# A change to a kernel

A Trainium2 kernel in raw Bass. Each change is traced through the code before it is run; then its result is given, and at the end why.

## The inputs

From the reference program:

~~~python
D_MODEL = 2048
BATCH = 1
SEQ = 256
DEPTH = 1
CHUNK = 64
Q_BLOCK = 128
ROPE_THETA = 10000.0
EPS = 1e-6
MIX_WIDTH = D_MODEL
HEAD_DIM = 128
A_WIDTH = MIX_WIDTH // 2
B_WIDTH = MIX_WIDTH - A_WIDTH
A_HEADS = A_WIDTH // HEAD_DIM
B_HEADS = B_WIDTH // HEAD_DIM
IDX_HEADS = 16
IDX_DIM = 64
TOPK_MAX = 256
SPLITS = (A_WIDTH, A_WIDTH, A_WIDTH, A_WIDTH, IDX_HEADS * IDX_DIM, IDX_DIM, IDX_HEADS,
          B_WIDTH, B_WIDTH, B_WIDTH, B_WIDTH)
N_IN = sum(SPLITS)
DEPTH_2 = 2
N_A = DEPTH_2 // 2
N_B = DEPTH_2 - N_A
POOL_WINDOWS = (2, 4, 8, 16)
N_POOL_GROUPS = len(POOL_WINDOWS)
POOL_GROUP = D_MODEL // N_POOL_GROUPS
N_DIFF_HEADS = D_MODEL // 256
DIFF_HEAD_DIM = D_MODEL // N_DIFF_HEADS // 2
V_HEAD_DIM = 2 * DIFF_HEAD_DIM
ROT_DIM = DIFF_HEAD_DIM // 4
ROPE_THETA_2 = 500000.0
D_FF = -(-8 * D_MODEL // (3 * 256)) * 256
_drawn_inputs = setup_inputs
def setup_inputs(seed=0):
    out = dict(first_inputs(seed))
    for name, value in second_inputs(seed + 1).items():
        if name != "x":
            out[name + "_2"] = value
    return out
def setup_inputs(seed=0):
    import zlib
    import numpy as np
    out = dict(_drawn_inputs(seed))
    spreads = {}
    factors = {'norm_g': 6.629,
     'q_norm_g': 8.0,
     'k_norm_g': 8.0,
     'idx_k_norm_g': 8.0,
     'hgrn_lb_logits': 8.0,
     'hgrn_norm_g': 27.035,
     'lambda_k1_2': 200.0,
     'lambda_k2_2': 200.0,
     'norm_mix_pre_2': 8.0,
     'norm_mix_post_2': 8.0,
     'norm_ffn_pre_2': 6.196,
     'norm_ffn_post_2': 8.0,
     'pool_scale_2': 6.328,
     'kv_norm_2': 8.0,
     'subln_gain_2': 38.973,
     'lambda_q1_2': 8.0}
    for name, (base, spread) in spreads.items():
        noise = np.random.default_rng([zlib.crc32(name.encode()), seed]).standard_normal(out[name].shape)
        drawn = base * np.exp(spread * noise) if base else spread * noise
        out[name] = jnp.asarray(drawn.astype(out[name].dtype))
    for name, factor in factors.items():
        out[name] = (out[name] * factor).astype(out[name].dtype)
    return out
~~~

## The kernel

This version passes the check below. Parts that the changes do not touch are left out, as marked.

~~~python
import numpy as np
import concourse.bass as bass
from concourse import mybir
F32 = mybir.dt.float32
F32R = mybir.dt.float32r
I32 = mybir.dt.int32
ALU = mybir.AluOpType
ACT = mybir.ActivationFunctionType
AX = mybir.AxisListType
P = 128
D = 2048
KT = D // P
T = 256
TT = T // P
HALF = 512
GW = 2 * HALF
# ... lines 17 to 19 left out
HEADS, HD = 8, 128
# ... lines 21 to 25 left out
FG = FF // HALF
# ... lines 27 to 34 left out
RING = 5
# ... lines 36 to 64 left out
class Stage:
    def __init__(self, name, groups, slabs, kt, halves, width, tiles, src, lhs, cols=SLAB, gain=None, k0=0):
        self.name, self.groups, self.slabs, self.kt = name, groups, slabs, kt
        self.halves, self.width, self.tiles = halves, width, tiles
        self.src = src
        self.lhs = lhs
        self.cols = cols
# ... lines 72 to 77 left out
def build(nc, t_in, out):
# ... lines 79 to 82 left out
    sem = nc.alloc_semaphore
    RAW0, HI0, X0, A0, G0, S0 = 0, 40, 72, 88, 120, 208
    raw = at("raw", [P, RING, SLAB], RAW0)
    lo = at("lo", [P, RING, SLAB], RAW0, F32R)
# ... lines 87 to 89 left out
    h_parts = at("h", [P, TT, 2, KT, P], A0, F32R)
    h_hi, h_lo = h_parts[:, :, 0], h_parts[:, :, 1]
    m_a = at("m_a", [P, TT, 2 * D], A0)
    gain_a = at("gain_a", [P, D], A0 + 24)
    g_hi = at("g_hi", [P, FT, T], G0, F32R)
    g_lo = at("g_lo", [P, FT, T], G0 + 44, F32R)
    proj = at("proj", [P, 9, TT, SEG], G0)
    I_Q, A_Q, A_K, A_V, A_G, R_F, R_Q, R_I, R_G = 0, 1, 2, 3, 4, 5, 6, 0, 8
# ... lines 98 to 103 stand in the diff
    shift_a, scale_a = at("shift_a", [P, GW], slot(8)), at("scale_a", [P, GW], slot(8) + 4)
    ada_sum = [shift_a, scale_a, tmp1, tmp2, gate[:, 0:GW], gate[:, GW:D]]
    ang = at("ang", [P, 4, TT * 96], X1)
    ada_raw = [at("ada_raw0", [P, SLAB], X0), at("ada_raw1", [P, SLAB], X1), at("ada_raw2", [P, SLAB], slot(8))]
    early_raw = [at(f"early_raw{i}", [P, SLAB], slot(1 + i)) for i in range(4)]
# ... lines 109 to 149 left out
    kv = at("kv", [P, 4, TT, GW], G0)
# ... lines 151 to 155 left out
    ho = at("ho", [P, TT, 2, KT // 2, P], G0 + 32, F32R)
# ... lines 157 to 165 left out
    gcols = at("gcols", [P, 8, KT], S0 + 0.5)
    gated = at("gated", [P, TT, HALF], S0 + 1)
    h_raw = at("h_raw", [P, 4, T], S0 + 1)
# ... lines 169 to 175 left out
    ones = at("ones", [P, P], S0 + 6.5)
    rows2 = at("rows2", [2 * KT, P], S0 + 7)
    rstd, c_col, lb_col = stats[:, 12:14], at("c_col", [P, KT], S0 + 6.3125), at("lb_col", [P, 2 * HEADS], S0 + 6.375)
    gs, sh = at("gs", [P, KT], S0 + 6.4375), at("sh", [P, KT], S0 + 7.5)
# ... lines 180 to 187 left out
    acc = nc.alloc_psum_tensor("acc", [P, 4, HALF], F32)
    wk = nc.alloc_psum_tensor("wk", [P, 4, HALF], F32)
    def wide(w, cols0, s0=0):
        def src(g, s, part):
            k = 2 * (s0 + s) + part
            return w[k * P:(k + 1) * P, cols0[g]:cols0[g] + GW], (part * GW, (part + 1) * GW), None
        return src
    def in_turn(n, col0=0):
        return [col0 + GW * g for g in range(n)]
# ... lines 197 to 206 left out
    def pool_src(g, s, part):
        v = t_in["w_pool_2"][0, 2 * g + s].rearrange("(k p) n -> p k n", p=P)
        return v[:, 2 * part:2 * part + 2, :], (part * 2 * HALF, (part + 1) * 2 * HALF), HALF
    def ffn_src(l):
        vs = [t_in[n][l].rearrange("(s k p) (g n) -> s g p k n", p=P, n=HALF, k=2)
              for n in ("w_ffn_gate_2", "w_ffn_up_2")]
        return lambda g, s, part: (vs[part][s, g], (part * HALF, None), "part")
# ... lines 214 to 217 left out
    def heads_out(k, t):
        return (ho_hi[:, t, k, :], ho_lo[:, t, k, :]) if k < KT // 2 else h(k, t)
    S = Stage
    st_first = S("first", 6, 4, 2, 2, HALF, 2, wide(w_in, FIRST), h)
    st_second = S("second", 6, 4, 2, 2, HALF, 2, wide(w_in, FIRST, 4), h, k0=KT // 2)
    st_small = S("small", 1, 2, 8, 1, SMALL, 1, small_src, h, cols=8 * SMALL)
    st_rest = S("rest", 3, 8, 2, 2, HALF, 2, wide(w_in, REST), h)
    st_out = S("out", 2, 8, 2, 2, HALF, 2, wide(t_in["w_out"][0], in_turn(2)), h)
    st_pool = S("pool", 2, 2, 4, 2, HALF, 2, pool_src, h, gain=N_POOL)
    st_gu = [S(f"gu{l}", FG, 8, 2, 2, HALF, 2, ffn_src(l), h, gain=(N_FFN0, N_FFN1)[l]) for l in range(2)]
    st_down = [S(f"down{l}", 2, FT // 2, 2, 2, HALF, 2, wide(t_in["w_ffn_down_2"][l], in_turn(2)), gt) for l in range(2)]
    st_k = S("k", 2, 8, 2, 2, HALF, 2, wide(t_in["w_kv_2"], in_turn(2)), h, gain=N_KV)
    st_v = S("v", 2, 8, 2, 2, HALF, 2, wide(t_in["w_kv_2"], in_turn(2, D)), h, gain=N_KV)
    st_q = S("q", 2, 8, 2, 2, HALF, 2, wide(t_in["w_q_2"][0], in_turn(2)), h, gain=N_Q)
    st_o = S("o", 2, 8, 2, 2, HALF, 2, wide(t_in["w_o_2"][0], in_turn(2)), heads_out)
# ... lines 233 to 235 left out
    for st in (st_rest, st_out, st_pool, st_gu[0], st_down[0], st_k, st_q, st_v, st_o, st_gu[1], st_down[1]):
        slabs += [(st, g, s) for g in range(st.groups) for s in range(st.slabs)]
    number = {(st.name, g, s): m for m, (st, g, s) in enumerate(slabs)}
    N_SLABS = len(slabs)
# ... lines 240 to 246 stand in the diff
    def ada_until(m):
        gates = sum(t <= m for t in GATE_AT)
        if m == 0:
            return N_RING + 1
        return N_MOD + gates if gates else min(N_START + max(0, 16 * (m - 1) // 18), N_MOD)
    def place(m):
        return N_RING + m
# ... lines 254 to 256 left out
    def ada_slot(a):
        if a < N_START:
            return raw[:, a % RING] if a < N_RING else early_raw[a - N_RING]
        return ada_raw[(a - N_START) % 3] if a < N_MOD else gate_raw[GATE_IN[a - N_MOD]]
    def added(a):
        return 2 * (a - sum(p < a for p in PE_ADA))
    use, done_no = {}, {}
# ... lines 264 to 275 left out
    raw_landed = [sem(f"raw_landed{r}") for r in range(RING)]
    early_landed = [sem(f"early_landed{i}") for i in range(4)]
# ... lines 278 to 280 left out
    ada_added, ada_turned, mod_ready = sem("ada_added"), sem("ada_turned"), sem("mod_ready")
# ... lines 282 to 287 left out
        sem(n) for n in ("consts_in", "rows_in", "gains_in", "x_in", "pos_in", "bc_in", "phase_in"))
    m_gained = sem("m_gained")
    gate_b_in, pool_in, post0_in, diff_in, post1_in = (
        sem(n) for n in ("gate_b_in", "pool_in", "post0_in", "diff_in", "post1_in"))
    vec_step, pool_step = sem("vec_step"), sem("pool_step")
    i_turned, small_turned, ik_squares, ik_turned = (
        sem(n) for n in ("i_turned", "small_turned", "ik_squares", "ik_turned"))
    head_squares, head_turned, heads_scaled, k_scaled, small_out = (
        sem(n) for n in ("head_squares", "head_turned", "heads_scaled", "k_scaled", "small_out"))
    rows_turned, cols_out, c_silu = sem("rows_turned"), sem("cols_out"), sem("c_silu")
    x0_squares, rstd0_ready = sem("x0_squares"), sem("rstd0_ready")
    angles_ready, tables_ready = sem("angles_ready"), sem("tables_ready")
    gate_summed, gate_ready = sem("gate_summed"), sem("gate_ready")
    x_squares, xn_ready, x_ready = sem("x_squares"), sem("xn_ready"), sem("x_ready")
    x_half, x_back = sem("x_half"), sem("x_back")
    m_rstd_ready = sem("m_rstd_ready")
# ... lines 304 to 309 stand in the diff
    stored = sem("stored")
    lb_ready, lb_exp, lb_out, ag_silu = sem("lb_ready"), sem("lb_exp"), sem("lb_out"), sem("ag_silu")
    a_turned, a_out_act, a_out_vec = sem("a_turned"), sem("a_out_act"), sem("a_out_vec")
    i_scored, i_relu, i_summed = sem("i_scored"), sem("i_relu"), sem("i_summed")
    a_scored, a_masked, a_max, a_exp = sem("a_scored"), sem("a_masked"), sem("a_max"), sem("a_exp")
    a_pturned, a_pT, a_summed, a_mixed = sem("a_pturned"), sem("a_pT"), sem("a_summed"), sem("a_mixed")
    r_turned, r_act, r_forget, r_keep, r_log = (
        sem(n) for n in ("r_turned", "r_act", "r_forget", "r_keep", "r_log"))
# ... lines 318 to 330 left out
    turn_no = {"first": 0, "second": 0, "small": 0, "rest": 0, "out": 1, "pool": 2, "gu0": 3, "k": 4, "q": 4, "v": 4,
# ... lines 332 to 336 left out
    def h_done(j):
        return KT + 8 * (j - 1)
# ... lines 339 to 343 left out
    T_LB, T_COLS, T_TURN, T_TABLES, T_GAINS = 5, 20, 21, 23, 25
# ... lines 345 to 351 left out
    K_FILLS, Q_FILLS, SCORES, TURNS, NORMS = 10, 1, 3, 5, 13
    D_VALUES_AT = {11: (0, 1), 12: (2,), 13: (3,)}
    def fills_at(stage, n):
        first = (K_FILLS, Q_FILLS)[stage]
        each = (2, 4)[stage]
        return range(8 * stage + each * (n - first), 8 * stage + each * (n - first + 1)) if 0 <= n - first < 8 // each else ()
    HEAD_BLOCKS = ((0, 0), (1, 0), (1, 1))
    def pool_sum(pool, step, src, dst):
        w = src.shape[-1]
        while w > 1:
            w //= 2
            o = src[:, :, 0:w] if w > 1 else dst.unsqueeze(2)
            step(pool.tensor_tensor(o, src[:, :, 0:w], src[:, :, w:2 * w], ALU.add))
# ... lines 365 to 383 left out
    def ada_part(a, part):
        k, c = 2 * (a % 8) + part, ADA_COLS[a // 8]
        return ada_w[k * P:(k + 1) * P, c:c + GW], ada_slot(a)[:, part * GW:(part + 1) * GW]
    block = nc.Block()
    block.__enter__()
    @block.sync
    def _(sp):
# ... lines 391 to 394 left out
        sp.dma_start(rows2[0:KT, :], t_in["c"][0].rearrange("(k p) -> k p", p=P)).then_inc(rows_in, 16)
        sp.dma_start(rows2[KT:2 * KT, :], t_in["hgrn_lb_logits"].rearrange("a (k p) -> (a k) p", p=P)).then_inc(rows_in, 16)
        def wait_summed(a):
            if a in PE_ADA:
                sp.wait_ge(ada_taken, PE_ADA.index(a) + 1)
            else:
                sp.wait_ge(ada_added, added(a + 1))
        for a in range(N_RING):
            if a >= RING:
                wait_summed(a - RING)
            for part in range(2):
                src, dst = ada_part(a, part)
                sp.dma_start(dst, src).then_inc(raw_landed[a % RING], 16)
        def early(first, last):
            for a in range(first, last):
                for part in range(2):
                    src, dst = ada_part(a, part)
                    sp.dma_start(dst, src).then_inc(early_landed[a - N_RING], 16)
        early(N_RING, N_RING + 1)
        for m in range(N_SLABS):
# ... lines 415 to 418 left out
            if m < RING:
                wait_summed(place(m) - RING)
            else:
                sp.wait_ge(slab_used, m - RING + 1)
            for part in range(2):
# ... lines 424 to 430 left out
                sp.dma_start(dst, src).then_inc(raw_landed[r], 16)
# ... lines 432 to 438 left out
    def _(pe):
        def product(st, g, s, tokens=range(TT), between=None):
# ... lines 441 to 446 left out
            if st is st_small:
                pe.wait_ge(h_ready, k_end)
# ... lines 449 to 458 left out
            for t in tokens:
                if st.lhs is not gt:
                    pe.wait_ge(h_ready, h_needed(st, k_end, t))
                for n in ([s] if st is st_pool else range(st.halves)):
                    b = st.bank(t, n)
                    if m == 0:
                        pe.wait_ge(mod_ready, (1, 2, 4, 4)[b])
# ... lines 466 to 468 left out
                    for kk in range(st.kt):
# ... lines 470 to 473 left out
                        if st is st_pool:
                            k, first, last, a = (2 * g + s) * 4 + kk, kk == 0, kk == 3, kk * HALF
                        else:
                            k, a = st.k(s, kk), (kk * st.halves + n) * st.width
                            first, last = s == 0 and kk == 0, s == st.slabs - 1 and kk == st.kt - 1
                        c = slice(a, a + st.width)
                        l_hi, l_lo = st.lhs(k, t)
                        pe.matmul(o, l_hi, w_hi[:, c], start=first, stop=False)
                        pe.matmul(o, l_hi, w_lo[:, c], start=False, stop=False)
                        mm = pe.matmul(o, l_lo, w_hi[:, c], start=False, stop=last)
# ... lines 484 to 486 left out
                    elif last:
# ... lines 488 to 492 left out
        def turner(j, block_of, ready):
            def turn(i):
                t, q = FILLS_OF[j][i]
                ready(t, q)
                if i >= 4:
                    pe.wait_ge(h_ready, h_done(j) + i - 3)
                for kk in range(4):
                    ins = pe.transpose(wk[:, i % 4, kk * P:(kk + 1) * P], block_of(4 * q + kk, t), ident[:])
                ins.then_inc(turned, 1)
# ... lines 502 to 521 left out
        def turns(turn, first, last):
            def fill():
                for i in range(first, last):
                    turn(i)
            return fill
        def in_pairs(turn, first, last):
            left = list(range(first, last))
# ... lines 529 to 532 left out
        def skewed_end(st, g, between, ahead=2):
            last = range(st.slabs - ahead, st.slabs)
            for s in last:
                product(st, g, s, (0,))
            for s in last:
                product(st, g, s, (1,), between if s == last[-1] else None)
        def skewed_start(st, turn, turned=2):
            product(st, 0, 0, (0,))
            product(st, 0, 1, (0,))
            turns(turn, turned, 4)()
# ... lines 543 to 550 left out
        def xn0_block(k, t):
            return xn0[:, t, k * P:(k + 1) * P]
        pe.wait_ge(consts_in, 16)
        pe.wait_ge(rows_in, 16 * 2)
        pe.transpose(acc[:, 1, 0:2 * KT], rows2[:], ident[0:2 * KT, 0:2 * KT]).then_inc(rows_turned, 1)
        pe.wait_ge(gains_in, 16 * 7)
        pe.transpose(acc[:, 0, 0:P], rows[:], ident[:]).then_inc(rows_turned, 1)
        def ada_columns(block, cols):
            pe.wait_ge(ada_added, added(8 * (block + 1)))
            for k in range(GW // P):
                ins = pe.matmul(cols[:, k:k + 1], ada_sum[block][:, k * P:(k + 1) * P], ones[:, 0:1],
                                start=True, stop=True)
            ins.then_inc(ada_turned, 1)
        def turn_xn(i):
            for kk in range(2):
                for t in range(TT):
# ... lines 567 to 592 stand in the diff
                ins = ada_direct(a, shift_col(f) if a < 8 else scale_col(f), f, f in BANK_FIRST[a < 8] and a in (2, 8))
            ins.then_inc(ada_taken, 1)
# ... lines 595 to 610 stand in the diff
        for b2 in range(4):
            fills.append([proj[:, I_Q, t, (2 * b2 + bb) * P:(2 * b2 + bb + 1) * P] for bb in range(2) for t in range(TT)])
        fills.append([ik2[:, t, :] for t in range(TT)])
        for seg in (A_Q, A_K):
            for hp in range(4):
# ... lines 616 to 707 left out
        def r_sum(i):
            t, quad = i // 2, i % 2
            for c in range(4):
                hd = 4 * quad + c
                o = wk[:, i, c * P:(c + 1) * P]
                pe.matmul(o, r_at[:, t, hd, :], proj[:, R_I, t, hd * HD:(hd + 1) * HD], start=True, stop=False,
                          skip_group_check=True)
                for half in range(2):
# ... lines 716 to 719 left out
                    ins = pe.matmul(wk[half * 64:half * 64 + 64, i, c * P:(c + 1) * P], r_qs[:, hd, tok:tok + 64],
                                    r_st[n - 1][:, hd, :], start=False, stop=True, skip_group_check=True)
            ins.then_inc(r_summed, 1)
        for m in range(N_FRONT):
            product(*slabs[m])
# ... lines 725 to 734 stand in the diff
                    ins = pe.transpose(wk[:, 0, t * P:t * P + SMALL], kiT[0:SMALL, t * P:(t + 1) * P],
                                       ident[0:SMALL, 0:SMALL])
                ins.then_inc(small_turned, 1)
            if m in (T_IFILL, T_IFILL + 1):
                if m == T_IFILL:
                    pe.wait_ge(h_ready, KT)
# ... lines 741 to 795 left out
        def gate_rows(s):
# ... lines 797 to 799 left out
            pe.wait_ge(h_ready, h_done(2))
            for b in range(4):
                pe.matmul(wk[:, b, :], ones[:], gate[:, b * HALF:(b + 1) * HALF], start=True, stop=True
# ... lines 803 to 811 left out
        def pool_turn(i):
            t, q = FILLS_OF[2][i]
            pe.wait_ge(bands_ready, len(POOL_W) * t + q + 1)
            if i >= 4:
                pe.wait_ge(h_ready, h_done(2) + i - 3)
            for kk in range(4):
# ... lines 818 to 820 left out
                else:
                    pe.matmul(wk[:, i % 4, c:c + P], x_block(k, 1), bands[:, q, 1, P:T], start=True, stop=False,
                              skip_group_check=True)
                    ins = pe.matmul(wk[:, i % 4, c:c + BAND_END - P], x_block(k, 0), bands[:, q, 0, P:BAND_END], start=False,
                                    stop=True, skip_group_check=True)
            ins.then_inc(turned, 1)
# ... lines 827 to 877 left out
        def d_fill(i):
# ... lines 879 to 885 left out
            for c, (hd, t) in enumerate([(hd, t) for hd in (2 * hp, 2 * hp + 1) for t in range(TT)]):
                if i < 8:
                    src = kv[:, hd // 8, t, (hd % 8) * HD:(hd % 8 + 1) * HD]
                else:
                    src = q2[:, t, hd * HD:(hd + 1) * HD]
# ... lines 891 to 912 left out
        def d_values(hd):
# ... lines 914 to 917 left out
            if hd >= 4:
                pe.wait_ge(h_ready, h_done(5) + hd - 3)
# ... lines 920 to 957 left out
    @block.scalar
    def _(act):
        made = [0]
        def conv(m):
            st = slabs[m][0]
            r = place(m) % RING
            act.wait_ge(raw_landed[r], 32 * (place(m) // RING + 1))
# ... lines 965 to 967 left out
            w = st.cols // n
            for kk in range(n):
                c, k = slice(kk * w, (kk + 1) * w), gain_k(m, kk)
                scale = 1.0 if st.gain is None else gcols[:, st.gain, k:k + 1]
                ins = act.activation(hi[:, m % HI_SLOTS, c], raw[:, r, c], ACT.Copy, scale=scale)
# ... lines 973 to 986 left out
        def split(j, first, last):
            for i in range(first, last):
                t, q = FILLS_OF[j][i]
                act.wait_ge(turned, 8 * j + i + 1)
                dst = ho_hi if j == 5 and q < 2 else h_hi
                act.activation(dst[:, t, 4 * q:4 * q + 4, :], wk[:, i % 4, :].rearrange("p (k c) -> p k c", k=4), ACT.Copy
                               ).then_inc(h_hi_made, 1)
        def split_first(j, st):
            split(j, 0, 4)
            conv_to(number[st.name, 0, 2])
            split(j, 4, 6)
# ... lines 998 to 1010 stand in the diff
            for t in range(TT):
                act.wait_ge(x_ready, 2 * (j - 2) + t + 1)
                act.activation(xn[:, t], x[:, t], ACT.Square, accum_out=stats[:, t:t + 1]).then_inc(x_squares, 1)
        for i, (name, l) in enumerate((("norm_g", 0), ("norm_mix_pre_2", 0), ("norm_ffn_pre_2", 0), ("kv_norm_2", None),
                                       ("norm_mix_pre_2", 1), ("norm_ffn_pre_2", 1))):
            v = t_in[name] if l is None else t_in[name][l]
            act.dma_start(rows[i * KT:(i + 1) * KT, :], v.rearrange("(k p) -> k p", p=P)).then_inc(gains_in, 16)
        act.dma_start(rows[6 * KT:8 * KT, :], t_in["ada_b"][0, 0:2 * D].rearrange("(k p) -> k p", p=P)
# ... lines 1019 to 1022 left out
        act.activation(c_col[:], c_col[:], ACT.Silu).then_inc(c_silu, 1)
        act.wait_ge(x_in, 16 * TT)
        for t in range(TT):
            act.activation(xn0[:, t], x[:, t], ACT.Square, accum_out=stats[:, t:t + 1]).then_inc(x0_squares, 1)
        act.wait_ge(rstd0_ready, 1)
# ... lines 1028 to 1033 stand in the diff
            split_modulated(i)
            conv_to(i)
        split_modulated(3)
        def seg_evac(st, g, seg, func=ACT.Copy):
            for t in range(TT):
                for n in range(2):
                    bank_wait(act, st, g, t, n)
                    act.activation(proj[:, seg, t, n * HALF:(n + 1) * HALF], acc[:, st.bank(t, n), :], func
                                   ).then_inc(acc_free[st.bank(t, n)], 1)
        def small_evac():
            bank_wait(act, st_small, 0, 0, 0)
            act.activation(kiT[0:SMALL, :], acc[0:SMALL, 0, 0:T], ACT.Copy).then_inc(acc_free[0], 1)
        turned_to = [(qiT, 2 * b2) for b2 in range(4)] + [(None, 0)] + [(qT, 2 * hp) for hp in range(4)] + \
                    [(kT, 2 * hp) for hp in range(4)]
        def a_fill_out(i):
# ... lines 1049 to 1051 left out
            act.activation(dst, wk[:, 2 + i % 2, 0:dst.shape[1]], ACT.Copy).then_inc(a_out_act, 1)
        def i_relus(j):
# ... lines 1054 to 1057 left out
            act.activation(relu[:, j % 2, :, 0:nk], wk[:, 0:2, 0:nk], ACT.Relu, scale=IDX_D ** -0.5).then_inc(i_relu, 1)
        def a_exps(j):
# ... lines 1060 to 1062 left out
            for e in range(2):
                act.activation(probs[:, hp, e, 0:nk], probs[:, hp, e, 0:nk], ACT.Exp,
                               bias=nmax[:, 2 * j + e:2 * j + e + 1],
                               accum_out=esum[:, 2 * j + e:2 * j + e + 1]).then_inc(a_exp, 1)
        def a_pts(j):
# ... lines 1068 to 1071 left out
            if t == 0:
                src = wk[:, 2, :].rearrange("p (e k q) -> p e k q", e=2, k=2)[:, :, 0, :]
                dst = probsT[:, hp].rearrange("p (e k) q -> p e k q", e=2)[:, :, 0, :]
            else:
                src = wk[:, 2, :]
                dst = probsT[:, hp].rearrange("p c q -> p (c q)")
            act.activation(dst, src, ACT.Copy).then_inc(a_pT, 1)
# ... lines 1079 to 1083 left out
        def head_sums(seg, t):
            first = 16 * (seg == A_K) + 8 * t
            seg_wait(act, st_second, 1 + (seg == A_K))
            if first:
                act.wait_ge(head_squares, first)
            for hd in range(HEADS):
                act.activation(sq_out[:, hd * HD:(hd + 1) * HD], proj[:, seg, t, hd * HD:(hd + 1) * HD], ACT.Square,
                               accum_out=head_sq[:, first + hd:first + hd + 1]).then_inc(head_squares, 1)
        def k_scale(t):
            act.wait_ge(heads_scaled, 1)
            for hd in range(HEADS):
                v, c = proj[:, A_K, t, hd * HD:(hd + 1) * HD], 16 + 8 * t + hd
                act.activation(v, v, ACT.Copy, scale=head_rstd[:, c:c + 1]).then_inc(k_scaled, 1)
        for m in range(N_FRONT):
            st, g, s = slabs[m]
            if s == st.slabs - 1:
# ... lines 1100 to 1103 left out
                if st is st_rest:
                    if g >= 1:
                        act.wait_ge(a_scored, 8)
                    seg_evac(st, g, REST_SEGS[g], ACT.Silu if g == 2 else ACT.Copy)
# ... lines 1108 to 1116 left out
            if m in (T_TURN, T_TURN + 1):
# ... lines 1118 to 1149 left out
            if m == T_RF + 1:
                act.wait_ge(lb_out, 1)
                act.wait_ge(r_act, 4)
                for hd in range(HEADS):
                    act.activation(r_k[:, hd, :], r_k[:, hd, :], ACT.Identity, bias=lb[:, hd:hd + 1],
                                   scale=omlb[:, hd:hd + 1]).then_inc(r_forget, 1)
# ... lines 1156 to 1168 left out
            if m == T_VALUES + 7:
# ... lines 1170 to 1172 left out
                act.activation(r_e[:], r_e[:], ACT.Exp, scale=-1.0).then_inc(r_exp, 1)
# ... lines 1174 to 1177 left out
            if m == T_RKL:
                act.wait_ge(r_ke_ready, 1)
                for i in range(4):
                    t, quad = i // 2, i % 2
                    act.wait_ge(r_klturned, i + 1)
                    act.activation(r_klT[:, t, 4 * quad:4 * quad + 4, :].rearrange("p a d -> p (a d)"), wk[:, i, :],
                                   ACT.Copy).then_inc(r_klout, 1)
# ... lines 1185 to 1191 left out
        for b in range(4):
            act.wait_ge(gate_summed, b + 1)
            act.activation(gate[:, b * HALF:(b + 1) * HALF], wk[:, b, :], ACT.Copy).then_inc(gate_ready, 1)
# ... lines 1195 to 1277 left out
        def ffn(l):
            st = st_gu[l]
            def evac(g):
                for t in range(TT):
                    bank_wait(act, st, g, t, 0)
                    act.activation(gated[:, t, :], acc[:, st.bank(t, 0), :], ACT.Silu,
                                   scale=rstd[:, t:t + 1]).then_inc(acc_free[st.bank(t, 0)], 1)
# ... lines 1285 to 1306 left out
        def q_evac(g):
            for t in range(TT):
                bank_wait(act, st_q, g, t, 0)
                act.activation(q2[:, t, g * GW:g * GW + HALF], acc[:, st_q.bank(t, 0), :], ACT.Copy,
                               scale=rstd[:, t:t + 1]).then_inc(acc_free[st_q.bank(t, 0)], 1)
        def d_exps(hd):
            for t in range(TT):
                j, nk = 2 * hd + t, (t + 1) * P
                act.wait_ge(d_max, j + 1)
                for e in range(2):
                    act.activation(s2[:, j % 4, e, 0:nk], s2[:, j % 4, e, 0:nk], ACT.Exp,
                                   bias=nmax[:, 2 * j + e:2 * j + e + 1],
# ... lines 1319 to 1327 left out
        def d_fills_out(stage, n):
            for i in fills_at(stage, n):
                if i % 2 == 0:
                    act.wait_ge(d_turned, i + 1)
                    hp = i % 8
                    act.activation((k2T, q2T)[stage][:, 2 * hp:2 * hp + 2, :].rearrange("p a t -> p (a t)"),
                                   wk[:, i % 4, :], ACT.Copy).then_inc(d_out_act, 1)
# ... lines 1335 to 1369 left out
    def _(vec):
        steps = [0]
        made, ada_next = [0], [0]
        def step(ins):
            steps[0] += 1
            ins.then_inc(vec_step, 1)
            vec.wait_ge(vec_step, steps[0])
        def ada(a):
            block, s = a // 8, a % 8
            if a < N_RING:
                vec.wait_ge(raw_landed[a % RING], 32 * (a // RING + 1))
            elif a < N_START:
                vec.wait_ge(early_landed[a - N_RING], 32)
            elif a < N_MOD:
                vec.wait_ge(ada_landed[(a - N_START) % 3], 32 * ((a - N_START) // 3 + 1))
# ... lines 1385 to 1389 left out
            for kk in range(2):
                k = 2 * s + kk
                src, dst = ada_slot(a)[:, kk * GW:(kk + 1) * GW], ada_sum[block]
# ... lines 1393 to 1399 left out
        def ada_to(a):
            while ada_next[0] < a:
                if ada_next[0] not in PE_ADA:
                    ada(ada_next[0])
                ada_next[0] += 1
        def conv(m):
# ... lines 1406 to 1408 left out
            w = st.cols // n
# ... lines 1410 to 1418 left out
        def conv_to(m):
            while made[0] <= min(m, N_SLABS - 1):
                ada_to(ada_until(made[0]))
# ... lines 1422 to 1431 left out
        def rsqrt(y, ss, n, t1, t2):
            step(vec.tensor_scalar(t1, ss, 1.0 / n, EPS, ALU.mult, ALU.add))
            step(vec.tensor_scalar(y.bitcast(I32), t1.bitcast(I32), -0.5, float(0x5F3759DF), ALU.mult, ALU.add))
            for _ in range(3):
                step(vec.tensor_tensor(t2, y, y, ALU.mult))
                step(vec.scalar_tensor_tensor(out=t2, in0=t2, scalar=-0.5, in1=t1, op0=ALU.mult, op1=ALU.mult))
                step(vec.scalar_tensor_tensor(out=y, in0=t2, scalar=1.5, in1=y, op0=ALU.add, op1=ALU.mult))
        def rsqrt_col(y, ss, s, u):
            step(vec.tensor_scalar(s, ss, -0.5 / D, -0.5 * EPS, ALU.mult, ALU.add))
            step(vec.tensor_scalar(y.bitcast(I32), s.bitcast(I32), -0.5, float(0x5F3759DF - 2 ** 30 - 2 ** 22), ALU.mult, ALU.add))
            for _ in range(3):
                step(vec.scalar_tensor_tensor(out=u, in0=y, scalar=s, in1=y, op0=ALU.mult, op1=ALU.mult))
                step(vec.scalar_tensor_tensor(out=y, in0=u, scalar=1.5, in1=y, op0=ALU.add, op1=ALU.mult))
        def split(j, first, last):
            for i in range(first, last):
# ... lines 1447 to 1450 left out
                vec.tensor_tensor(part_lo[:, t, k, :], wk[:, i % 4, :].rearrange("p (k c) -> p k c", k=4), part_hi[:, t, k, :],
                                  ALU.subtract).then_inc(h_ready, 1)
# ... lines 1453 to 1460 left out
        def split_modulated(i):
            vec.wait_ge(h_hi_made, 2 * i + 2)
            k = slice(2 * i, 2 * i + 2)
            vec.tensor_tensor(h_lo[:, :, k, :], h_raw[:, 2 * i % 4:2 * i % 4 + 2].rearrange("p k (t c) -> p t k c", t=TT),
                              h_hi[:, :, k, :], ALU.subtract).then_inc(h_ready, 2)
        def modulation():
            c = slice(8, 16)
            vec.wait_ge(ada_turned, 5)
            step(vec.tensor_tensor(sh[:, c], wk[:, 2, 0:8], gcols[:, B_SHIFT, c], ALU.add))
            vec.wait_ge(ada_turned, 6)
            step(vec.tensor_tensor(gs[:, c], wk[:, 3, 0:8], gcols[:, B_SCALE, c], ALU.add))
            vec.tensor_tensor(gs[:, c], gs[:, c], gcols[:, N_MIX, c], ALU.mult).then_inc(mod_ready, 1)
        def first_scales(signal, first, last):
            vec.wait_ge(ada_turned, signal)
            for k in range(first, last):
                ins = vec.tensor_scalar(gs[:, k:k + 1], acc[:, SCALE_BANK[k // 2], k % 4:k % 4 + 1],
                                        gcols[:, B_SCALE, k:k + 1], gcols[:, N_MIX, k:k + 1], ALU.add, ALU.mult)
            ins.then_inc(mod_ready, (last - first) // 2)
# ... lines 1479 to 1483 left out
        vec.tensor_copy(c_col[:], acc[:, 1, 0:KT]).then_inc(cols_out, 1)
        step(vec.tensor_copy(lb_col[:], acc[:, 1, KT:2 * KT]))
        vec.wait_ge(c_silu, 1)
        ada_to(2)
        vec.wait_ge(rows_turned, 2)
        step(vec.tensor_copy(gcols[:].rearrange("p a k -> p (a k)"), acc[:, 0, 0:P]))
        step(vec.memset(ones[:], 1.0))
        step(vec.tensor_scalar(gcols[:, B_SCALE, :], gcols[:, B_SCALE, :], 1.0, None, ALU.add))
        ada_to(7)
# ... lines 1493 to 1508 stand in the diff
        split_modulated(3)
        def tables():
            vec.wait_ge(xn_ready, TT)
            vec.wait_ge(pos_in, 16)
            step(vec.tensor_copy(pos_f[:], pos_i[:]))
# ... lines 1514 to 1523 left out
            step(vec.tensor_scalar(A[3], A[2], 1.0 / TWO_PI, MAGIC, ALU.mult, ALU.add))
            step(vec.tensor_scalar(A[3], A[3], MAGIC, None, ALU.subtract))
            for c in (C1, C2, C3):
                step(vec.scalar_tensor_tensor(out=A[2], in0=A[3], scalar=-c, in1=A[2], op0=ALU.mult, op1=ALU.add))
# ... lines 1528 to 1531 left out
            vec.tensor_scalar(A[1], A[3], -1.0, float(np.pi / 2), ALU.mult, ALU.add).then_inc(angles_ready, 1)
# ... lines 1533 to 1539 left out
        def lower():
            vec.wait_ge(lb_exp, 1)
            step(vec.tensor_tensor(omlb, lb_col[:, 0:8], lb_col[:, 8:16], ALU.add))
            step(vec.reciprocal(omlb, omlb))
            step(vec.tensor_tensor(lb, lb_col[:, 0:8], omlb, ALU.mult))
            vec.tensor_scalar(omlb, lb, -1.0, 1.0, ALU.mult, ALU.add).then_inc(lb_out, 1)
# ... lines 1546 to 1551 left out
        def i_sum(j):
# ... lines 1553 to 1555 left out
            for b in range(2):
# ... lines 1557 to 1560 left out
                else:
                    vec.wait_ge(i_summed, 2 * j + b)
                    ins = vec.scalar_tensor_tensor(out=score[:, t, 0:nk], in0=r, scalar=w, in1=score[:, t, 0:nk],
                                                   op0=ALU.mult, op1=ALU.add)
                ins.then_inc(i_summed, 1)
        def top_rounds(t, first, last):
            nk = (t + 1) * P
            if first == 0:
                vec.wait_ge(i_summed, 16 * (t + 1))
                step(vec.memset(score[0:64, t, t * P + 64:nk], NOT_ADMISSIBLE))
            for _ in range(first, last):
# ... lines 1572 to 1574 left out
            if last == NSEL // 8:
                step(vec.tensor_scalar(score[:, t, 0:nk], score[:, t, 0:nk], TAKEN_BELOW, MASKED, ALU.is_ge, ALU.mult))
        def a_mask(j):
# ... lines 1578 to 1582 left out
            for e in range(2):
                c = 8 * t + 2 * hp + e
                ins = vec.scalar_tensor_tensor(out=probs[:, hp, e, 0:nk], in0=wk[:, j % 2, e * T:e * T + nk],
                                               scalar=head_rstd[:, c:c + 1], in1=score[:, t, 0:nk],
                                               op0=ALU.mult, op1=ALU.add)
# ... lines 1588 to 1636 left out
        def rope_index(v, a, b, heads, t, last):
# ... lines 1638 to 1645 left out
            vec.tensor_tensor(v[:, :, 1, :], a[:, :, 1, :], b[:, :, 0, :], ALU.add).then_inc(last, 1)
# ... lines 1647 to 1658 left out
        def rope_heads(seg, t):
# ... lines 1660 to 1666 left out
            vec.tensor_tensor(v, a, b, ALU.add).then_inc(head_turned, 1)
# ... lines 1668 to 1671 left out
        for m in range(N_FRONT):
            st, g, s = slabs[m]
            if st is st_second and s == st.slabs - 1:
                for t in range(TT):
                    for n in range(2):
# ... lines 1677 to 1679 left out
                        vec.tensor_tensor(o, acc[:, b, :], o, ALU.add).then_inc(acc_free[b], 1)
# ... lines 1681 to 1794 left out
        def x_evac(g, t, n):
# ... lines 1796 to 1802 left out
            vec.tensor_tensor(x[:, t, c], x[:, t, c], gated[:, t, :], ALU.add).then_inc(x_piece, 1)
# ... lines 1804 to 1824 left out
        def add_normed(m, t, half):
            c = slice(half * GW, (half + 1) * GW)
            vec.scalar_tensor_tensor(out=x[:, t, c], in0=m[:, t, c], scalar=stats[:, 10 + t:11 + t], in1=x[:, t, c],
                                     op0=ALU.mult, op1=ALU.add).then_inc((x_half, x_ready)[half], 1)
# ... lines 1829 to 1938 left out
        def d_mask(hd):
            for t in range(TT):
# ... lines 1941 to 1944 left out
                vec.scalar_tensor_tensor(out=s2[:, j % 4, :, 0:nk],
# ... lines 1946 to 1948 left out
                                         op0=ALU.mult, op1=ALU.add).then_inc(d_masked, 1)
# ... lines 1950 to 1952 left out
        def d_combine(hd):
# ... lines 1954 to 1958 left out
            for t in range(TT):
# ... lines 1960 to 1963 left out
                vec.scalar_tensor_tensor(out=w2[:, j % 4, 0:nk], in0=s2[:, j % 4, 1, 0:nk], scalar=r1,
                                         in1=w2[:, j % 4, 0:nk], op0=ALU.mult, op1=ALU.add).then_inc(d_combined, 1)
# ... lines 1966 to 1982 left out
        def lam_gains():
            vec.wait_ge(diff_in, 16 * 7)
            step(vec.tensor_tensor(lam4[:, 0:2, :], lam4[:, 0:2, :], lam4[:, 2:4, :], ALU.mult))
            vec.tensor_reduce(lam_s, lam4[:, 0:2, :], AX.X, ALU.add).then_inc(lam_sums, 1)
# ... lines 1987 to 1994 left out
        for n in range(V_STEPS):
# ... lines 1996 to 1999 left out
            if n == 1:
                vec.wait_ge(lam_exp, 1)
                step(vec.tensor_tensor(nlam, lam_e[:, 1:2], lam_e[:, 0:1], ALU.subtract))
                step(vec.tensor_scalar(nlam, nlam, -LAMBDA_INIT, None, ALU.add))
# ... lines 2004 to 2024 left out
    @block.gpsimd
    def _(pool):
        steps = [0]
        def step(ins):
            steps[0] += 1
            ins.then_inc(pool_step, 1)
            pool.wait_ge(pool_step, steps[0])
        pool.wait_ge(xn_ready, TT)
        step(pool.memset(gate[:, 0:GW], 0.0))
        pool.dma_start(gate[0:1, 0:GW], t_in["ada_b"][0:1, 2 * D:2 * D + GW]).then_inc(gate_b_in, 16)
# ... lines 2035 to 2042 left out
        for a in range(N_START, N_MOD):
            if a < N_START + 2:
                pool.wait_ge(early_landed[3], 32)
            elif a == N_START + 2:
# ... lines 2047 to 2049 left out
            for part in range(2):
                src, dst = ada_part(a, part)
                pool.dma_start(dst, src).then_inc(ada_landed[(a - N_START) % 3], 16)
            if a == N_START + 2:
                early_rows()
        def gate_slab(i, sem, value):
            pool.wait_ge(sem, value)
            for part in range(2):
                src, dst = ada_part(N_MOD + i, part)
# ... lines 2059 to 2065 stand in the diff
        gate_slab(10, ada_added, added(N_MOD + 9))
        gate_slab(11, ada_added, added(N_MOD + 10))
        gate_slab(12, ada_added, added(N_MOD + 11))
        gate_slab(13, a_scored, 8)
        pool.wait_ge(r_act, 8)
        pool.memset(r_at[:], 0.0).then_inc(r_at_clear, 1)
        gate_slab(14, ada_added, added(N_MOD + 14))
        gate_slab(15, r_klturned, 4)
# ... lines 2074 to 2076 left out
        pool.wait_ge(h_ready, h_done(2))
# ... lines 2078 to 2082 left out
        for i in range(8):
            t, p = POOL_ORDER[i]
            c = slice(p * HALF, (p + 1) * HALF)
# ... lines 2086 to 2097 left out
        for buf, rotated, st in ((kv, k2_rotated, st_k), (q2, q2_rotated, st_q)):
            for g in range(2):
                seg_wait(pool, st, g)
                for t in range(TT):
                    part = kv[:, g, t, :] if buf is kv else q2[:, t, g * GW:(g + 1) * GW]
# ... lines 2103 to 2111 left out
                    step(pool.tensor_tensor(x2, tm[2], tm[3], ALU.add))
# ... lines 2113 to 2117 left out
    block.__exit__(None, None, None)
# ... lines 2119 to 2136 left out
~~~

## The check

Each version is built for the chip and then run in the instruction-level simulator with its race detector on. The run must end, and the outputs must be finite and agree with the reference within bounds. A version can fail by a data race, a semaphore race, a deadlock, NaN or inf, wrong values, a read of memory that it has not written, or a refusal by the build. The simulator fills memory that was never written with NaN and refuses most reads of bytes that still belong to an earlier tile.

## Change 1, to the kernel above

~~~diff
--- before.py
+++ after.py
@@ -98,6 +98,7 @@
     def slot(i):
         return G0 + 8 * i
     xn0 = at("xn0", [P, TT, D], slot(5))
+    xnT = [xn0[:, i // 2, GW + i % 2 * HALF:GW + (i % 2 + 1) * HALF] for i in range(4)]
     tmp1 = at("tmp1", [P, SEG], G0 + 79)
     tmp2 = at("tmp2", [P, SEG], G0 + 83)
     gate = at("gate", [P, D], slot(7))
@@ -240,7 +241,7 @@
     N_FRONT = number["out", 0, 0]
     ADA_COLS = (0, D, GW, D + GW, 2 * D, 2 * D + GW)
     N_ADA, N_MOD, N_START, N_RING = 48, 32, 16, 12
-    PE_ADA = (2, 5, 8, 11, 13, 15)
+    PE_ADA = (2, 5, 8, 11)
     SCALE_BANK = (0, 1, 2, 2)
     GATE_AT = (21, 22, 23, 24, 25, 27, 29, 30, 47, 49, 52, 54, 55, 66, 68, 72)
     GATE_IN = (1, 3, 2, 1, 3, 2, 3, 2, 0, 4, 0, 4, 0, 3, 3, 0)
@@ -304,6 +305,7 @@
     x_piece = sem("x_piece")
     bands_ready, pool_rstd = sem("bands_ready"), sem("pool_rstd")
     rstd_ready = sem("rstd_ready")
+    xn_parked = sem("xn_parked")
     turned, h_hi_made, h_ready = sem("turned"), sem("h_hi_made"), sem("h_ready")
     g_turned, g_hi_made, g_ready = sem("g_turned"), sem("g_hi_made"), sem("g_ready")
     m_squares = sem("m_squares")
@@ -567,26 +569,23 @@
                     b = (kk * TT + t) * P
                     ins = pe.transpose(wk[:, i % 4, b:b + P], xn0_block(2 * i + kk, t), ident[:])
             return ins
-        def ada_direct(a, cols, f, first=False, last=False):
+        def ada_direct(a, cols, f, first=False):
             for part in range(2):
                 k, b = 2 * (a % 8) + part, part * GW + f * P
                 ins = pe.matmul(cols, ada_slot(a)[:, b:b + P], c_col[:, k:k + 1], start=first and part == 0, stop=False,
                                 skip_group_check=True)
-            if last:
-                ins = pe.matmul(cols, ada_sum[a // 8][:, f * P:(f + 1) * P], ones[:, 0:1], start=False, stop=True,
-                                skip_group_check=True)
             return ins
+        def summed(block, cols, f):
+            return pe.matmul(cols, ada_sum[block][:, f * P:(f + 1) * P], ones[:, 0:1], start=False, stop=True,
+                             skip_group_check=True)
         def shift_col(f):
             return acc[:, 3, f:f + 1]
         def scale_col(f):
             return acc[:, SCALE_BANK[f // 2], f % 4:f % 4 + 1]
         BANK_FIRST = ((0, 2, 4), (0,))
         pe.wait_ge(c_silu, 1)
-        for a in PE_ADA[:-1]:
-            if a < N_RING:
-                pe.wait_ge(raw_landed[a % RING], 32 * (a // RING + 1))
-            else:
-                pe.wait_ge(early_landed[a - N_RING], 32)
+        for a in PE_ADA:
+            pe.wait_ge(raw_landed[a % RING], 32 * (a // RING + 1))
             if a == 8:
                 pe.wait_ge(ada_added, added(4))
             for f in range(8):
@@ -595,16 +594,17 @@
             if a == 8:
                 pe.wait_ge(ada_added, added(8))
                 for f in range(8):
-                    ins = pe.matmul(shift_col(f), ada_sum[0][:, f * P:(f + 1) * P], ones[:, 0:1], start=False, stop=True,
-                                    skip_group_check=True)
+                    ins = summed(0, shift_col(f), f)
                 ins.then_inc(ada_turned, 1)
                 pe.wait_ge(xn_ready, TT)
-                for i in range(4):
+                for i in range(4, 8):
                     turn_xn(i).then_inc(turned, 1)
-        pe.wait_ge(early_landed[N_START - 1 - N_RING], 32)
+        for i in range(4):
+            pe.wait_ge(xn_parked, i + 1)
+            turn_xn(i).then_inc(turned, 1)
         pe.wait_ge(ada_added, added(N_START))
         for f in range(8):
-            ins = ada_direct(N_START - 1, scale_col(f), f, last=True)
+            ins = summed(1, scale_col(f), f)
             if f in (1, 3, 7):
                 ins.then_inc(ada_turned, 1)
         fills = []
@@ -725,10 +725,6 @@
             if m == T_COLS:
                 ada_columns(2, wk[:, 2, 0:8])
                 ada_columns(3, wk[:, 3, 0:8])
-            if m == T_TURN:
-                pe.wait_ge(mod_ready, 5)
-                for i in range(4, 8):
-                    turn_xn(i).then_inc(turned, 1)
             if m == T_IK - 1:
                 seg_wait(pe, st_small, 0)
                 for t in range(TT):
@@ -998,13 +994,17 @@
             conv_to(number[st.name, 0, 3])
             split(j, 6, 8)
         def split_modulated(i):
-            act.wait_ge(turned, i + 1)
+            if i < 4:
+                act.wait_ge(turned, 4 + i + 1)
+            else:
+                act.wait_ge(xn_parked, i - 3)
             act.wait_ge(mod_ready, (1, 2, 4, 4, 5, 5, 5, 5)[i])
             if i >= 2:
                 act.wait_ge(h_ready, 2 * (i - 1))
             for k in (2 * i, 2 * i + 1):
-                src = wk[:, i % 4, (k % 2) * T:(k % 2 + 1) * T]
-                act.activation(h_raw[:, k % 4], src, ACT.Identity, bias=sh[:, k:k + 1], scale=gs[:, k:k + 1])
+                src = (wk[:, i] if i < 4 else xnT[i - 4])[:, (k % 2) * T:(k % 2 + 1) * T]
+                if i:
+                    act.activation(h_raw[:, k % 4], src, ACT.Identity, bias=sh[:, k:k + 1], scale=gs[:, k:k + 1])
                 act.activation(h_hi[:, :, k, :], src.rearrange("p (t c) -> p t c", t=TT), ACT.Identity,
                                bias=sh[:, k:k + 1], scale=gs[:, k:k + 1]).then_inc(h_hi_made, 1)
         def squares(j):
@@ -1028,6 +1028,9 @@
         act.wait_ge(x0_squares, TT)
         for t in range(TT):
             act.activation(xn0[:, t], x[:, t], ACT.Copy, scale=rstd[:, t:t + 1]).then_inc(xn_ready, 1)
+        act.wait_ge(turned, 4)
+        for i in range(4):
+            act.activation(xnT[i], wk[:, i, :], ACT.Copy).then_inc(xn_parked, 1)
         conv_to(0)
         split_modulated(0)
         for i in (1, 2):
@@ -1493,16 +1496,20 @@
         vec.wait_ge(x0_squares, TT)
         rsqrt(rstd[:], stats[:, 0:2], D, stats[:, 4:6], stats[:, 6:8])
         vec.sem_inc(rstd0_ready, 1)
-        ada_to(10)
+        ada_to(13)
         vec.wait_ge(ada_turned, 1)
         step(vec.tensor_tensor(sh[:, 0:8], acc[:, 3, 0:8], gcols[:, B_SHIFT, 0:8], ALU.add))
-        ada_to(13)
         conv_to(0)
         ada_to(N_START)
         first_scales(2, 0, 2)
+        vec.wait_ge(mod_ready, 1)
+        vec.wait_ge(turned, 5)
+        for k in range(2):
+            ins = vec.tensor_scalar(h_raw[:, k], wk[:, 0, k * T:(k + 1) * T], gs[:, k:k + 1], sh[:, k:k + 1], ALU.mult, ALU.add)
+        step(ins)
+        split_modulated(0)
         first_scales(3, 2, 4)
         first_scales(4, 4, 8)
-        split_modulated(0)
         for i in (1, 2):
             conv_to(i)
             split_modulated(i)
@@ -2059,7 +2066,7 @@
                 pool.dma_start(dst, src).then_inc(gate_landed[GATE_IN[i]], 16)
         for i, before in enumerate((N_MOD - 3, N_MOD - 2, N_MOD - 1, N_MOD, N_MOD + 1, N_MOD + 2, N_MOD + 4, N_MOD + 5)):
             gate_slab(i, ada_added, added(before + 1))
-        gate_slab(9, turned, 8)
+        gate_slab(9, h_ready, KT)
         gate_slab(8, head_turned, 2 * TT)
         step(pool.memset(gate[:, GW:D], 0.0))
         pool.dma_start(gate[0:1, GW:D], t_in["ada_b"][0:1, 2 * D + GW:3 * D]).then_inc(gate_b_in, 16)
~~~

### Trace

**Step 1. Hunks in order.**
- `xnT[i]`: four 512-column views of `xn0[:, i//2, 1024:2048]`.
- `PE_ADA` loses 13 and 15.
- New semaphore `xn_parked`.
- PE prelude: `summed` is split from `ada_direct`; turns 4..7 go first into `wk` banks 0..3; turns 0..3 follow after `xn_parked`; block 1 is finished by `summed(1, ...)`.
- The PE turns at `T_TURN` and their `mod_ready` 5 wait are removed.
- ACT `split_modulated`: new waits and sources, with no `h_raw` write for i = 0.
- ACT copies `wk` banks into `xnT`.
- DVE: `ada_to(13)` is moved up; `h_raw[:, 0:2]` is computed from `wk[:, 0]`.
- Pool: `gate_slab(9)` waits on `h_ready` KT.

**Step 2. Do the parked copies overwrite columns still to be turned?** `turn_xn(i)` reads blocks k = 2i, 2i+1. Turns 4..7 read columns 1024..2047 of both tiles; turns 0..3 read 0..1023. `xnT[0]`, `xnT[1]` are tile 0 columns 1024..1535 and 1536..2047; `xnT[2]`, `xnT[3]` are the same in tile 1. ACT does `act.wait_ge(turned, 4)` first, and the fourth increment sits on the last transpose of turn 7. TensorE matmuls complete in program order, so every read of columns 1024 up is finished. Turns 0..3 never touch those columns.

**Step 3. Bank reuse in `wk`.** Turn 4 fills bank 0 and turn 7 bank 3. ACT copies bank i to `xnT[i]`, then increments `xn_parked`. PE turn i waits `xn_parked >= i + 1`. While PE writes bank 0, ACT may read bank 1: separate banks. Layout: a turn puts block kk, tile t at `(kk * TT + t) * P`; the split slices `(k % 2) * T` for 256 columns and views them as `(t c)`. For i = 5, `xnT[1]` holds turn 5, k = 10, 11. The match is right.

**Step 4. Counts of `turned`.** Turns 4..7 give 1..4 and turns 0..3 give 5..8. `4 + i + 1` gives 5 for i = 0 and 8 for i = 3. The total stays 8, so `8 * j + i + 1` for later j holds. For i = 4..7, `xn_parked` 1..4 covers ACT's own writes.

**Step 5. Is block 1 still summed in full?** PE takes 8 and 11; DVE takes 9, 10, 12, 13, 14, 15. `added(16)` = 2·(16−4) = 24, and PE waits for it before `summed(1, ...)`. In `ada`, a = 13..15 wait `early_landed[1..3]` at 32. The flag `start` falls at a = 8 for f = 0, 2, 4, first in banks 0, 1, 2; a = 11 and the sums accumulate. The `wk` transposes lie in other banks. Block 0 keeps 2 and 5 on PE and `summed(0, ...)`.

**Step 6. `ada_taken` with four entries.** SP waits for it for slabs 2, 5 in the ring and for slabs `7 + m` in m = 0..4, namely 8 (m = 1) and 11 (m = 4). `PE_ADA.index(11) + 1` = 4, and the loop increments four times. Nothing printed waits for 5.

**Step 7. Can the engines form a cycle?** PE at a = 8 needs `added(8)` and `xn_ready`; DVE reaches both by `ada_to(13)` and the earlier rsqrt. ACT then parks, and PE goes through a = 11 to turns 0..3. DVE gets `ada_turned` 1, runs `conv_to(0)` with ACT's conv of slab 0 (issued after the parking, which needs only `turned` 4), and `ada_to(16)`. PE sums, DVE does `first_scales(2, 0, 2)` for `mod_ready` 1. ACT split 0 needs `turned` 5 and `mod_ready` 1; DVE `split_modulated(0)` needs that split's `h_hi_made` 2. Then `first_scales(3, ...)` and `(4, ...)` release split 1 and the later ones. PE product 0 stops at bank 1 until `mod_ready` 2, which waits on no product. The SP lines that issue early slabs 13..15 are left out. The wait chain closes.

**Step 8. The removed `mod_ready` 5 wait on PE.** It kept turns 6 and 7 off banks 2 and 3 until `modulation` had read them. The wait at `T_IFILL` for `h_ready` KT now stands there: it needs ACT splits 4..7, which wait `mod_ready` 5. Before the `T_IK - 1` transposes, `seg_wait(pe, st_small, 0)` follows products that waited `h_ready` to k_end. At `T_COLS`, PE overwrites banks 2 and 3 only after products needing `h_ready` 8, after splits 2 and 3.

**Step 9. Lifetime of `xnT`.** It lies in the upper halves of slots 5 and 6 until ACT's splits 4..7. `gate_slab(9, h_ready, KT)` now waits until those reads are done; the old `turned` 8 would have come too early. That pool wait comes after gate slabs 0..7 and depends on none after it. A first-half evacuation into slot 5 could come no earlier than the end of a group; its lines are left out.

**Step 10. DVE's `h_raw` for i = 0.** DVE waits `mod_ready` 1 for its own `gs`, and `sh` was closed by `step`. Operands are PSUM in, SBUF out, two fp32 [P,1] scalars: legal. `step(ins)` on the second instruction covers the first on a FIFO engine. `split_modulated(0)` reads afterwards. ACT first rewrites `h_raw[:, 0:2]` at i = 2, after `h_ready` 2. Two roundings against ACT's single one leave ulp-scale differences that the lo part carries.

**Step 11. Do ACT and DVE read `wk` bank 0 together?** Yes: both are released by `turned` 5 and `mod_ready` 1, and nothing orders ACT's `h_hi` read against DVE's. The Trainium skill's PSUM page says that two engines on one bank and quadrant collide on silicon, reads against reads included. As data, neither access writes, so no value depends on order. Whether the simulator's detector counts two reads as a bank conflict is not settled by the printed lines. This stays the one open hazard.

**Step 12. Weighing.** Ordering, counts, layout and lifetimes hold wherever lines are printed. The riskiest data move is `xnT` over `xn0`, closed by `act.wait_ge(turned, 4)`. The only remaining fault candidate is the simultaneous bank 0 read, which would appear as a PSUM conflict if reads are counted. The forecast is a pass, with that conflict as the alternative.

Verdict before the run: it passes the check (chance of passing: 64 in 100).

### Result

The version failed with a data race.

~~~text
PsumBankConflict: PSUM bank conflict (core 0): DVE READ(wk) and the earlier Activation READ(wk) both use PSUM bank 4, partitions 0-31, and nothing orders them: the earlier instruction is Activation instruction #22 and engine DVE is only synchronized with Activation instructions through #20.
Prior Instruction I-14370 : ACT Activation out=[dt.float32r@h_53_set+128:[[8192, 128], [4096, 2], [1, 128]]] in=[dt.float32@wk_set+256:[[2048, 128], [1, 256]], dt.float32@sh_153_set+1:[[16, 128], [1, 1]], dt.float32@gs_152_set+1:[[16, 128], [1, 1]], 0] func=ActivationFunctionType.Identity  update:S[h_hi_made]++1
Current Instruction I-17095 : DVE TensorScalarPtr wait:S[turned]>=5 out=[dt.float32@h_raw_134_set:[[1024, 128], [1, 256]]] in=[dt.float32@wk_set:[[2048, 128], [1, 256]], dt.float32@gs_152_set:[[16, 128], [1, 1]], dt.float32@sh_153_set:[[16, 128], [1, 1]]] op0=AluOpType.mult reverse0=False op1=AluOpType.add reverse1=False apply_transpose=False is_tensor_scalar_addr=False is_scalar_tensor_tensor=False is_tensor_tensor_scan=False negate_second_output=False 
~~~

## Trying a fix

Step 11 found this fault. Activation #22, I-14370, is the k = 1 `h_hi` read at `wk_set+256`. The DVE I-17095 read of the same bank, `wk[:, 0]`, waits only for `turned` 5 and `mod_ready` 1, neither of which covers #22.

~~~diff
--- before.py
+++ after.py
@@ -1505,4 +1505,5 @@
         vec.wait_ge(mod_ready, 1)
         vec.wait_ge(turned, 5)
+        vec.wait_ge(h_hi_made, 2)
         for k in range(2):
             ins = vec.tensor_scalar(h_raw[:, k], wk[:, 0, k * T:(k + 1) * T], gs[:, k:k + 1], sh[:, k:k + 1], ALU.mult, ALU.add)
~~~

ACT raises `h_hi_made` to 2 on its second read of bank 0, so both DVE reads now follow both ACT reads. ACT reaches that point with `turned` 5 and `mod_ready` 1, already given, so no cycle arises; the other banks it reads next are different ones. No count or space changes. The remaining risk is a second fault hidden in left-out lines, above all the longer life of `xnT` in slots 5 and 6. Chance of passing: 82 in 100.

The patched version passed the check.

The run confirms that the added wait orders the reads, and it shows no second fault; the patched version was not run on a chip. The patch cures the fault. It gives up the overlap of the two engines on that bank. `first_scales(3, ...)` and `(4, ...)` stood behind ACT's split 0 already, because the `split_modulated(0)` in front of them waits for `h_hi_made` 2. DVE still computes `h_raw[:, 0:2]`. ACT could instead wait until DVE's loop is finished; that order was not run.

## Why change 1 failed

The rule that decides the case is on the Trainium skill's PSUM page and in the message: two engines on one bank and quadrant conflict unless something orders them, reads against reads included. Before the change ACT alone read the bank in split 0, and DVE took `h_raw` from SBUF after waiting for `h_hi_made`. That page measured ScalarE-read with VectorE-read raising `PSUM_COLLISION`, readers mostly getting wrong data. A chip would be exposed to harm whenever the reads overlap in time.

The trace in hindsight. Step 11 found the exact pair of accesses and cited the right rule, then discounted it: "As data, neither access writes, so no value depends on order." That does not hold when the accesses collide, since by the cited page colliding readers mostly get wrong data. It also left open whether the detector counts two reads as a conflict; the printed lines did not say so, but the run shows that it does. Step 12 then forecast a pass despite this open hazard. Its claim that ordering holds wherever lines are printed is false as well, since both unordered reads stand in printed lines.

Step 10 checked operands, rounding and `h_raw` reuse for the same instruction, but not its PSUM neighbour on ACT. The wait it needed, `h_hi_made` 2, stood only inside the `split_modulated(0)` that follows the loop. Steps 2, 4 and 6 hold: the parking is ordered by `turned` 4, the turns still total 8, and `ada_taken` is waited for up to 4.

To carry over. When a change lets a second engine read or write a PSUM bank, look for a wait that orders the two engines on that bank and quadrant. Two reads, even of different columns, need that order as much as a write does.
